# A change to a kernel

A Trainium2 kernel in raw Bass. Each change is traced through the code before it is run; then its result is given, and at the end why.

## The inputs

From the reference program:

~~~python
D_MODEL = 1024
BATCH = 1
SEQ = 512
DEPTH = 2
DEC_BATCH = 8
DEC_SEQ = 4
PAST_LEN = 2048
PAGE_SIZE = 128
N_EVEN = (DEPTH + 1) // 2
N_ODD = DEPTH // 2
EPS = 1e-6
D_FF = ((8 * D_MODEL // 3 + 255) // 256) * 256
POOL_WIDTH = D_MODEL // 4
POOL_WINDOWS = (2, 4, 8, 16)
POOL_GROUPS = len(POOL_WINDOWS)
POOL_GDIM = POOL_WIDTH // POOL_GROUPS
POOL_BUF = max(POOL_WINDOWS) - 1
ML_HEADS = 4
ML_WIDTH = D_MODEL - POOL_WIDTH
ML_DH = ML_WIDTH // ML_HEADS
ML_CHUNK = 64
FORGET_BIAS = 3.0
EVEN_IN = POOL_WIDTH + 4 * ML_WIDTH + 2 * ML_HEADS
NSA_HEADS = 12
HEAD_DIM = 64
NSA_WIDTH = NSA_HEADS * HEAD_DIM
KV_HEADS = 2
GQ = NSA_HEADS // KV_HEADS
KV_W = KV_HEADS * HEAD_DIM
CMP_STRIDE = 16
CMP_BLOCK = 2 * CMP_STRIDE
CMP_LEAD = CMP_BLOCK // CMP_STRIDE - 1
SEL_BLOCK = 64
RATIO = SEL_BLOCK // CMP_STRIDE
SEL_TOPN = 16
WINDOW = 512
Q_BLOCK = 64
CONV_CH = D_MODEL - NSA_WIDTH
CONV_K = 3
ODD_IN = NSA_WIDTH + 6 * KV_W + 3 * NSA_HEADS + 3 * CONV_CH
~~~

The reference program's inputs, by name, type and shape:

~~~text
x_prompt: float32 [1, 512, 1024]
x_sample: float32 [8, 4, 1024]
state_pool: float32 [1, 8, 15, 256]
state_mlstm_c: float32 [1, 8, 4, 192, 192]
state_mlstm_n: float32 [1, 8, 4, 192]
state_mlstm_m: float32 [1, 8, 4]
cache_nsa_kv: float32 [1, 160, 128, 4, 2, 64]
state_win_kv: float32 [1, 8, 512, 2, 2, 64]
state_conv: float32 [1, 8, 2, 256]
page_table: int32 [8, 16]
norm_g: float32 [2, 3, 1024]
final_g: float32 [1024]
w_ffn_in: float32 [2, 2, 1024, 5632]
w_ffn_out: float32 [2, 2, 2816, 1024]
w_in_even: float32 [1, 1024, 3336]
b_gate_even: float32 [1, 8]
w_pool: float32 [1, 4, 64, 64]
pool_scale: float32 [1, 256]
w_out_even: float32 [1, 1024, 1024]
w_in_odd: float32 [1, 1024, 2340]
cmp_pos_w: float32 [1, 2, 32]
cmp_w: float32 [1, 2, 64, 64]
cmp_b: float32 [1, 2, 64]
conv_w: float32 [1, 3, 256]
w_out_odd: float32 [1, 1024, 1024]
~~~

## The kernel

This version passes the check below. Parts that the changes do not touch are left out, as marked.

~~~python
from contextlib import ExitStack
import numpy as np
import concourse.bass as bass
from concourse import mybir
F32 = mybir.dt.float32
F32R = mybir.dt.float32r
I32 = mybir.dt.int32
ALU = mybir.AluOpType
ACT = mybir.ActivationFunctionType
AX = mybir.AxisListType
ds = bass.ds
D = 1024
NK = D // 128
SEQ = 512
NB = 8
NT = 4
TS = NB * NT
T = SEQ + TS
HALF = T // 2
SPLIT = SEQ - HALF
PAST = 2048
PAGE = 128
NPG = PAST // PAGE
# ... lines 24 to 29 left out
KTILES = 5
NH = 12
HD = 64
GQ = 6
NCP = SEQ // 16 - 1
NCS = PAST // 16 - 1
NBLK = PAST // 64 + 1
# ... lines 37 to 51 left out
def make_consts():
# ... lines 53 to 97 left out
    rs = np.where(real, sl[np.minimum(g * GQ + hq, NH - 1)], 1.0)
# ... lines 99 to 110 left out
    def take(self, *shape):
        n = int(np.prod(shape))
        assert self.at + n <= self.size, (self.at, n, self.size)
        v = self.tensor[:, self.at:self.at + n]
        self.at += n
        if len(shape) == 2:
            v = v.rearrange("p (a b) -> p a b", a=shape[0])
        if len(shape) == 3:
            v = v.rearrange("p (a b c) -> p a b c", a=shape[0], b=shape[1])
        return v
# ... lines 121 to 123 left out
    def after(self, ins):
        ins.then_inc(self.sem, 1)
        self.n += 1
        self.eng.wait_ge(self.sem, self.n + self.moving)
# ... lines 128 to 135 left out
def trunk(nc, x_prompt, x_sample, state_pool, state_mlstm_c, state_mlstm_n, state_mlstm_m,
# ... lines 137 to 142 left out
    with ctx:
# ... lines 144 to 148 left out
        A_SIZE, G_SIZE = 14080, 2 * NPG * 512
# ... lines 150 to 171 left out
        ps = ctx.enter_context(nc.psum_tensor("ps", [128, 8, 512], F32))
        def const(name, rows=128):
            a, n = CAT[name]
            return cst[0:rows, a:a + n]
        ident, ones = const("ident"), const("ones")
        gain = lambda r, c: vecs[:, 8 * r + c:8 * r + c + 1]
        V_POOL, V_CONV = 56, 58
# ... lines 179 to 270 left out
        def pe_ffn(pe, f, base):
# ... lines 272 to 330 left out
            pe.sem_inc(step_done, STEPS_FFN)
# ... lines 332 to 369 left out
        def dve_ffn(dve, f, base):
# ... lines 371 to 388 left out
            for p, (k0, n) in enumerate(PASSES):
# ... lines 390 to 392 left out
                for j in range(8, n):
                    up(UP_AT[p] + j, p, 0)
                    if j == n - 2:
                        dve.wait_ge(up_free, 24 * f + 2 + k0 + n - 1)
                        dve.sem_inc(down_free, 2)
                for c in range(NK):
                    m = DOWN_AT[p] + c
                    dve.wait_ge(part_done, PART * f + m + 1)
                    dve.scalar_tensor_tensor(out=halves(x[:, c]), in0=banks(down_bank(c, p)), scalar=0.5,
                                             in1=halves(x[:, c]), op0=ALU.mult, op1=ALU.add).then_inc(down_free, 1)
# ... lines 403 to 409 left out
        def dve_add(dve, q, base, per, scale):
            with dve.Fori(0, 2) as i:
                for u in range(2):
                    dve.wait_ge(step_done, base + per * (u + 1) + i * (2 * per))
                    for c in range(2):
                        xs = x[:, ds(i * 4 + 2 * u + c, 1)].rearrange("p a (s t) -> p (a s) t", s=2)
                        add = dve.scalar_tensor_tensor(out=xs, in0=banks(4 * u + 2 * c), scalar=scale,
                                                       in1=xs, op0=ALU.mult, op1=ALU.add)
                    add.then_inc(down_free, 1)
# ... lines 419 to 427 left out
        def pool_squares(po, r):
            for c in range(1, ADDS[r] + 1):
# ... lines 430 to 432 left out
                po.tensor_tensor(sq_sum, sq[0] if c == 1 else sq_sum, sq[c % 2], ALU.add).then_inc(acc_ready, 1)
# ... lines 434 to 456 left out
        def act_norm(act, r):
# ... lines 458 to 471 left out
            act.activation(halves(rinv), banks(MEAN_BANK[r]), ACT.Sqrt, bias=const("eps")).then_inc(rms_ready, 1)
# ... lines 473 to 480 left out
        def dve_norm(dve, r):
            if r in FFN_NORM:
# ... lines 483 to 486 left out
                dve.sem_inc(up_free, 2)
                dve.sem_inc(gated_ready, 2)
# ... lines 489 to 522 left out
        def flip(pe, out, in_):
            k, m = in_.shape[0], int(np.prod(in_.shape[1:]))
            if k == 128 and m == 128:
                return pe.transpose(out, in_, ident)
            return pe.matmul(out, in_, ident[0:k, 0:k], start=True, stop=True)
        def pe_load(pe):
            pe.wait_ge(inputs_in, 80)
            flip(pe, ps[:, 7, 0:64], gain_rows[0:64, :]).then_inc(x_flipped, 1)
# ... lines 531 to 581 left out
        A, G = Arena(arena_t, A_SIZE), Arena(pages_t, G_SIZE)
# ... lines 583 to 629 left out
        ein, wp_in, n_in, zeroed, gchain = (sem(n) for n in ("ein", "wp_in", "n_in", "zeroed", "gchain"))
# ... lines 631 to 654 left out
        c_stored, waited = sem("c_stored"), sem("waited")
# ... lines 656 to 716 left out
        def pool_even(po, C):
            po.wait_ge(down_free, DOWN_BASE[1])
            po.memset(wp_bd[:, :, :], 0.0).then_inc(zeroed, 1)
# ... lines 720 to 723 left out
            po.wait_ge(zeroed, 1)
# ... lines 725 to 730 left out
            po.memset(uep[:, :, 0:15], 0.0).then_inc(zeroed, 1)
            po.wait_ge(zeroed, 2)
# ... lines 733 to 766 left out
            for t in range(4):
                po.tensor_tensor(vw[:, t, :, 0:DH], vtok[:, t].rearrange("p (h e) -> p h e", h=H4),
                                 wkcol[:, t].unsqueeze(2).broadcast_to([128, H4, DH]), ALU.mult).then_inc(vw_ready, 1)
            po.tensor_scalar(vw[:, :, :, DH], wkcol[:, 0:4], 1.0, None, ALU.mult).then_inc(vw_ready, 1)
            for hd in range(H4):
# ... lines 772 to 778 left out
                if hd == 2:
                    po.wait_ge(s_done, 3 * H4)
                    po.memset(q_all, 0.0).then_inc(zeroed, 1)
# ... lines 782 to 823 left out
        def pe_even(pe):
# ... lines 825 to 857 left out
            def flip_gates():
# ... lines 859 to 868 left out
                flip(pe, ps[0:NB, 0, 64:68], drow[0:4, 96:104]).then_inc(cols_flip, 1)
# ... lines 870 to 893 left out
            pe.sem_inc(step_done, 7)
# ... lines 895 to 1087 left out
        def act_even(act):
            act.wait_ge(gf_ready, 3)
            act.activation(g_e[0:4], g_x[0:4], ACT.Exp).then_inc(gl_ready, 1)
            act.wait_ge(gl_ready, 1)
            act.activation(g_l[0:4], g_e[0:4], ACT.Ln, bias=1.0).then_inc(gl_ready, 1)
            act_even_split(act, 2)
            act.wait_ge(epart_done, 2)
            for c in range(2):
                for s, lo, hi, at in ((0, 0, HALF, 0), (1, 0, SPLIT, HALF)):
                    act.copy(uep[:, c, 15 + at:15 + at + hi - lo], ps[:, 4 + 2 * c + s, lo:hi]).then_inc(u_ready, 1)
                last = ps[:, 5 + 2 * c, SPLIT:HALF]
                act.copy(u_last[:, c, :], last)
                act.copy(ues[:, c, :, 15:15 + NT], last.rearrange("p (b t) -> p b t", b=NB)).then_inc(u_ready, 1)
            act.sem_inc(epart_out, 1)
# ... lines 1102 to 1108 left out
            for m in range(2, EPARTS):
# ... lines 1110 to 1131 left out
                if m == 3:
                    act.wait_ge(gate_rows, 4)
                    act.activation(drow[0:4, 64:104], drow[0:4, 64:104], ACT.Exp)
                    act.activation(g_wk[0:4], g_wk[0:4], ACT.Exp).then_inc(wk_ready, 1)
            act.wait_ge(ypool_done, 1)
            for c in range(2):
                act.activation(halves(mixed[:, c]), banks(2 * c), ACT.Copy,
                               scale=vecs[:, V_POOL + c:V_POOL + c + 1]).then_inc(ypool_ready, 1)
            def weights(hd):
# ... lines 1141 to 1145 left out
                for j in range(3):
                    o, n = OFF[j]
                    act.activation(w[:, o:o + n], ps[:, 6, 128 * j + 128:SEQ], ACT.Exp, bias=acol[:, j, hd:hd + 1],
                                   scale=-1.0).then_inc(w_ready, 1)
                act.activation(w[:, 0:512], w[:, 0:512], ACT.Exp, scale=-1.0).then_inc(w_ready, 1)
            def floor(hd):
# ... lines 1152 to 1154 left out
                act.activation(em, ps[:, 5, :], ACT.Exp, scale=-1.0).then_inc(em_ready, 1)
# ... lines 1156 to 1179 left out
            act.activation(em_s, ps[:, 2, 0:384].rearrange("p (c q t) -> p c q t", c=6, q=2)[:, :, 0, :], ACT.Exp,
                           scale=-1.0).then_inc(dact_ready, 1)
            act.wait_ge(zeroed, 3)
# ... lines 1183 to 1192 left out
            act.activation(wts[0:TS], wts[0:TS], ACT.Exp, scale=-1.0).then_inc(dact_ready, 1)
# ... lines 1194 to 1203 left out
        def dve_even(dve, C):
            dve.wait_ge(epart_done, 1)
            dve.wait_ge(ein, 64)
            dve.tensor_scalar(halves(g_i[0:4]), banks(0, 4), b_i[0:4], None, ALU.add).then_inc(gf_ready, 1)
            C.after(dve.tensor_copy(halves(g_f[0:4]), ps[32:36, 0:2, 0:HALF]))
            dve.tensor_scalar(g_f[0:4], g_f[0:4], b_f[0:4], None, ALU.add).then_inc(gf_ready, 1)
# ... lines 1210 to 1219 left out
            C.after(dve.tensor_tensor_scan(g_e[0:4, 0:SEQ], one, g_f[0:4, 0:SEQ], 0.0, ALU.mult, ALU.add))
            C.after(dve.tensor_copy(bs[:, :, 0], fs[:, :, 0]))
            for t in range(1, NT):
                C.after(dve.tensor_tensor(bs[:, :, t], bs[:, :, t - 1], fs[:, :, t], ALU.add))
# ... lines 1224 to 1231 left out
            C.after(dve.tensor_tensor(m, g_e[0:4], M, ALU.add))
# ... lines 1233 to 1239 left out
            dve.tensor_tensor(g_wk[0:4, SEQ:T].rearrange("p (b t) -> p b t", b=NB), as_,
                              Ms[:, :, 3].unsqueeze(2).broadcast_to([4, NB, NT]), ALU.subtract).then_inc(gate_rows, 1)
# ... lines 1242 to 1250 left out
            for q in range(2):
                dve.tensor_scalar(wkm[:, q], wkcol[:, 4], const("round_mask")[:, q:q + 1], None, ALU.mult)
            dve.tensor_tensor(wkb[0:TS], wkcol[0:TS, 4].unsqueeze(2).broadcast_to([TS, H4, NB]),
                              const("of_batch", TS).unsqueeze(1).broadcast_to([TS, H4, NB]), ALU.mult).then_inc(cols_ready, 1)
# ... lines 1255 to 1263 left out
            late, late_s = const("late"), const("late_s", TS)
# ... lines 1265 to 1280 left out
            for hd in range(H4):
# ... lines 1282 to 1294 left out
                for i, (c, a, b, _) in enumerate(pieces(hd)):
# ... lines 1296 to 1302 left out
            dve.tensor_tensor(qna.rearrange("p c (b t) -> p c b t", b=NB), aq.rearrange("p c (b t) -> p c b t", b=NB),
                              ps[:, 2, 384:432].rearrange("p (c b) -> p c b", c=6).unsqueeze(3).broadcast_to([128, 6, NB, NT]),
# ... lines 1305 to 1307 left out
            C.after(dve.tensor_tensor(wts[0:TS], row4(0), acol[0:TS, 4].unsqueeze(2).broadcast_to([TS, H4, TS]), ALU.subtract))
            dve.tensor_tensor(wts[0:TS], wts[0:TS], late_s.unsqueeze(1).broadcast_to([TS, H4, TS]), ALU.max
# ... lines 1310 to 1321 left out
            for n in range(NB * H4):
# ... lines 1323 to 1326 left out
                dve.scalar_tensor_tensor(out=c, in0=c, scalar=dec_s[0:EC, hd, b:b + 1], in1=ps[0:EC, 3 + b % 4, 0:2 * DH],
                                         op0=ALU.mult, op1=ALU.add).then_inc(cn_ready, 1)
            dve.wait_ge(dd_done, 3)
            for hd in range(H4):
                dve.scalar_tensor_tensor(out=nS[0:NB, hd], in0=nS[0:NB, hd], scalar=dec_b[0:NB, hd:hd + 1],
                                         in1=ps[0:NB, hd // 2, DH * (hd % 2):DH * (hd % 2) + DH],
                                         op0=ALU.mult, op1=ALU.add).then_inc(ddve_ready, 1)
# ... lines 1334 to 1337 left out
            dve.sem_inc(down_free, 2)
            dve_add(dve, 1, STEP_EOUT, 1, 1.0)
        A, G = Arena(arena_t, A_SIZE), Arena(pages_t, G_SIZE)
        SEGS = [(0, 0, HALF, 0), (1, 0, SPLIT, HALF)]
        kvtok = A.take(KTILES, 6 * 128)
        ktS, ktW = A.take(T), A.take(T)
        gts = A.take(KTILES, 3 * NH)
        yconv = A.take(2, T)
        oT = A.take(GQ, T)
        qB = A.take(NB, 64)
        cmp_a = A.take(2, 9)
# ... lines 1349 to 1355 stand in the diff
        half_ring = lambda i: ring[:, i, SLOT // 2:SLOT]
        NU = 8 * GQ
        qTp = A.take(GQ, SEQ)
        mn, rsum, coef = A.take(6, 2), A.take(4, 4), A.take(4, 4)
        mc, cc = A.take(2, 8), A.take(2, 8)
        bias = ns[:, 0:4 * SEQ].rearrange("p (u g k) -> p u g k", u=2, g=2)
        sc_p = ns[:, 4 * SEQ:4 * SEQ + 512].rearrange("p (u n) -> p u n", u=2)
        prob = [ring[:, i // 4, 1024 * (i % 4):1024 * (i % 4) + 1024].rearrange("p (g k) -> p g k", g=2) for i in range(6)]
        probT = [half_ring(1)[:, 1024 * i:1024 * i + 1024].rearrange("p (g k) -> p g k", g=2) for i in range(2)]
# ... lines 1365 to 1371 stand in the diff
        pre_k = A2.take(2, 2, 128)
        hflat = h[:, :, :].rearrange("p c t -> p (c t)")
        H = Arena(hflat, NK * T)
        pT = H.take(23, 128)
        preS, kcS, vcS = H.take(2, 256), H.take(2, 128), H.take(2, 128)
        sS, sW = ns[:, 0:PAST + TS], ns[:, PAST + TS:PAST + TS + 512 + TS]
        ktc = [half_ring(0)[:, 1024 * i:1024 * i + 1024].rearrange("p (b k) -> p b k", b=2) for i in range(2)]
        pages = pages_t[:, :].rearrange("p (b g n) -> p b g n", b=2, g=NPG)
        cvp, cvs = G.take(2, 2 + SEQ), G.take(2, NB, 2 + NT)
# ... lines 1381 to 1390 left out
        pre_done, pre_ready, kc_done, kc_ready, vc_ready = (sem(n) for n in (
            "pre_done", "pre_ready", "kc_done", "kc_ready", "vc_ready"))
# ... lines 1393 to 1400 left out
        selv_in, SELV_0 = c_in[0], 32 * NB
        selk_in_b = table_keys_in
        cmp_in_b, CMP_B0 = cp_stored, 32 * H4
        selv_in_b, SELV_B0 = c_stored, 16 * NB * H4
        qP_ready = sem("qP_ready")
        scs_done, negc_ready, expc_ready, pc_ready, imp_done = (sem(n) for n in (
            "scs_done", "negc_ready", "expc_ready", "pc_ready", "imp_done"))
        tk_done, ktc_ready, sk_done, sk_ready, new_done = (sem(n) for n in (
            "tk_done", "ktc_ready", "sk_done", "sk_ready", "new_done"))
        negs_ready, exps_ready, tp_done, pTa_ready, pTv_ready = (sem(n) for n in (
            "negs_ready", "exps_ready", "tp_done", "pTa_ready", "pTv_ready"))
        pvs_done, os_ready, ot_done = sem("pvs_done"), sem("os_ready"), sem("ot_done")
# ... lines 1413 to 1436 left out
                    v = slot(n, 8, 256)
                    at = i * 512 + 256 * u
                    load(sp, n, [(v[64 * g:64 * g + 64, 0:GQ], wh[g][:, :, ds(at, 256)]) for g in range(2)], i * 2)
                    sp.dma_start(v[:, GQ:8], wo[768:D].rearrange("(k p) n -> p k n", p=128)[:, :, ds(at, 256)]
                                 ).then_inc(oconv_in[n % 2], 16)
# ... lines 1442 to 1451 stand in the diff
                    lo, hi = max(0, 16 * (c - 1)), min(128, 16 * (c - 1) + 32)
                    j = lo - 16 * (c - 1)
                    po.dma_start(cmp_a[lo:hi, kv, c:c + 1],
                                 cmp_pos_w[0, kv, j:j + hi - lo].rearrange("(j o) -> j o", o=1)).then_inc(cm_in, 16)
                for g in range(2):
                    r = slice(64 * g, 64 * g + 64)
                    po.dma_start(cmp_bd[r, kv, r], cmp_w[0, kv]).then_inc(cm_in, 16)
            for g in range(2):
                r = slice(64 * g, 64 * g + 64)
                po.dma_start(k_bias[r], cmp_b[0, 0].rearrange("(d o) -> d o", o=1)).then_inc(cm_in, 16)
                po.dma_start(v_bias[:, r], cmp_b[0, 1:2, :].broadcast_to([128, HD])).then_inc(cm_in, 16)
# ... lines 1463 to 1467 left out
            po.dma_start(kv_rows_p[0, 0].rearrange("(t p) r g d -> p t (r g d)", p=128), kvtok[:, 0:4, 0:512]).then_inc(stored, 16)
            po.dma_start(kv_rows_s[0].rearrange("b t r g d -> (b t) (r g d)"), kvtok[0:TS, 4, 0:512]).then_inc(stored, 16)
            po.dma_start(win_p[0, 0].rearrange("(t p) r g d -> p t (r g d)", p=128), kvtok[:, 0:4, 512:768]).then_inc(stored, 16)
            for b in range(NB):
                po.dma_start(win_s[0, b, 508:512].rearrange("k r g d -> k (r g d)"),
                             kvtok[NT * b:NT * b + NT, 4, 512:768]).then_inc(stored, 16)
# ... lines 1474 to 1477 left out
            for c in range(2):
                tap = lambda j: vecs[:, V_CONV + 2 * j + c:V_CONV + 2 * j + c + 1]
                y, t = yconv[:, c], cv_t
                for o, tmp, e, w in ((y[:, 0:SEQ], t[:, 0:SEQ], cvp[:, c], SEQ),
# ... lines 1482 to 1484 left out
                    for j in (1, 2):
                        C.after(po.tensor_scalar(tmp, e[..., j:j + w], tap(j), None, ALU.mult))
                        C.after(po.tensor_tensor(o, o, tmp, ALU.add))
# ... lines 1488 to 1500 left out
            for i in range(1, LAST + 1):
# ... lines 1502 to 1511 left out
                for g in range(NPG):
                    load_page(po, page[g], 1, g, 384, 512, selv_in_b)
                page = page_next
        def pool_queries(po):
            def scale(s):
# ... lines 1517 to 1521 left out
            wide = lambda a: a.unsqueeze(2).broadcast_to([128, 8, 32])
# ... lines 1523 to 1530 left out
            for w in range(NU // 2):
# ... lines 1532 to 1534 left out
                for br in range(2):
                    scale(2 * w + br)
# ... lines 1537 to 1541 left out
        def load_page(eng, page, b, g, lo, hi, landed):
            eng.dma_start(pages[:, b, g, lo:hi],
# ... lines 1544 to 1549 left out
        def load_keys(sp):
            for s, n in ((crow_stored, 32), (conv_ready, 2), (pre_ready, 1), (kc_ready, 1), (vc_ready, 1), (table_keys_in, 16)):
                sp.wait_ge(s, n)
            for b in range(2):
                for g in range(NPG):
# ... lines 1555 to 1557 left out
                    load_page(sp, page, b, g, 384, 512, selv_in)
# ... lines 1559 to 1563 left out
            for i in range(1, LAST + 1):
# ... lines 1565 to 1573 left out
                for g in range(NPG):
                    load_page(sp, page[g], 0, g, 384, 512, selv_in)
# ... lines 1576 to 1578 left out
        PAGES = 16 * 2 * NPG
        HALF_PAGES = 16 * NPG
# ... lines 1581 to 1589 left out
        def pe_odd(pe):
# ... lines 1591 to 1620 left out
            for p in range(GQ):
# ... lines 1622 to 1634 left out
                if p % 3 == 2:
                    pe.sem_inc(step_done, 1)
# ... lines 1637 to 1656 left out
            pe.wait_ge(pre_ready, 1)
            pe.matmul(ps[:, 2, 0:32], cmp_bd[:, 0], pre_p[:, 0:32], start=True, stop=True)
            pe.matmul(ps[:, 3, 0:128], pre_p[:, 32:160], cmp_bd[:, 1], start=True, stop=True).then_inc(kc_done, 1)
# ... lines 1660 to 1676 left out
        def pe_queries(pe):
            def cmp_scores(p):
                if p >= 2:
                    pe.wait_ge(o_ready, p - 1)
                for g in range(2):
                    r = slice(64 * g, 64 * g + 64)
# ... lines 1683 to 1688 left out
            def cmp_flip(p):
                pe.wait_ge(cs_pool, 2 * p + 2)
                for g in range(2):
                    mm = pe.transpose(ps[:, 6 + p % 2, 256 + 128 * g:384 + 128 * g], sc_p[:, p % 2, 128 * g:128 * g + 128], ident)
                mm.then_inc(cs_flip, 1)
            def scores(s):
# ... lines 1695 to 1698 left out
                for g in range(2):
                    r = slice(64 * g, 64 * g + 64)
# ... lines 1701 to 1703 left out
            def flips(s):
                j = s % 8 // 2
                pe.wait_ge(scaled, 2 * s + 2)
                for g in range(2):
                    if s >= 1:
                        pe.wait_ge((pt_act, pt_dve)[g], s)
                    for t in range(j + 1):
                        mm = pe.transpose(ps[:, 4 + g, 128 * t:128 * t + 128], prob[s % 6][:, g, 128 * t:128 * t + 128], ident)
                    mm.then_inc(t_done, 1)
            def weigh(s):
# ... lines 1714 to 1725 left out
                for t in range(j + 1):
                    for g in range(2):
                        mm = pe.matmul(o[64 * g:64 * g + 64], kvtok[:, t, at + 64 * g:at + 64 * g + 64],
# ... lines 1729 to 1745 left out
        def pe_compress_pair(pe, i):
            pe.wait_ge(cmp_in, PAGES + i * HALF_PAGES)
            if i > 0:
                pe.wait_ge(cmp_in_b, CMP_B0 + i * HALF_PAGES)
            for kv in range(2):
                for r in range(5):
                    at = STRIP + 1 - 8 * r
                    for j in range(4 if r < 4 else 3):
                        mm = pe.matmul(ps[32 * j:32 * j + 32, 0, 256 * kv:256 * kv + 256], band[:, kv, at:at + 32],
                                       pages[:, :, 4 * j + r, 128 * kv:128 * kv + 128], start=(r == 0),
# ... lines 1756 to 1758 left out
            for kv in range(2):
                for b in range(2):
                    mm = pe.transpose(ps[:, 1, 256 * kv + 128 * b:256 * kv + 128 * b + 128], pre_k[:, kv, b], ident)
            mm.then_inc(pre_done, 1)
        def pe_pair(pe, i, last=False):
            row = lambda b: slice(64 * b, 64 * b + 64)
            pe.wait_ge(pair_free, i + 1)
            def flip_keys(c):
                if c == 0:
                    pe.wait_ge(selk_in, PAGES + i * HALF_PAGES)
                    if i > 0:
                        pe.wait_ge(selk_in_b, i * HALF_PAGES + 16)
# ... lines 1771 to 1774 left out
                for b in range(2):
                    for t in range(4):
                        src = pages[:, b, 4 * c + t, 256:384] if c < 4 else wst_[:, b, t, 0:128]
                        mm = pe.transpose(ps[:, (0, 6)[c % 2] + b, 128 * t:128 * t + 128], src, ident)
                mm.then_inc(tk_done, 1)
            pe.wait_ge(pre_ready, i + 2)
            pe.matmul(ps[:, 2, 0:256], cmp_bd[:, 0], preS[:, 0, :], start=True, stop=True)
            for b in range(2):
                mm = pe.matmul(ps[0:NCS, 3, 128 * b:128 * b + 128], preS[:, 1, 128 * b:128 * b + NCS], cmp_bd[:, 1],
# ... lines 1784 to 1788 left out
            for b in range(2):
                mm = pe.matmul(ps[row(b), 4, 0:NCS], qP[:, b], kcS[:, b, 0:NCS], start=True, stop=True)
            mm.then_inc(scs_done, 1)
            pe.wait_ge(vc_ready, i + 2)
            for c in range(5):
# ... lines 1794 to 1798 left out
                for b in range(2):
                    mm = pe.matmul(ps[row(b), 2 + c % 2, :], qP[:, b], ktc[c % 2][:, b], start=True, stop=True)
                mm.then_inc(sk_done, 1)
            for b in range(2):
                pe.matmul(ps[row(b), 5, 0:TS], qP[:, b], ktS[:, SEQ:T], start=True, stop=True)
# ... lines 1804 to 1841 stand in the diff
                for t in range(KTILES):
                    r = tok_tile(t)
                    act.copy(kvtok[0:r, t, 384 * u:384 * u + 384], ps[0:r, (5 * u + t) % 8, 0:384]).then_inc(kv_ready, 1)
            act.wait_ge(step_done, STEP_ODD + 3)
            act.activation(gts[:, 0:4].rearrange("p t n -> p (t n)"), ps[:, 7, 0:4 * 3 * NH], ACT.Sigmoid)
            act.activation(gts[0:TS, 4], ps[0:TS, 7, 4 * 3 * NH:5 * 3 * NH], ACT.Sigmoid).then_inc(gt_ready, 1)
# ... lines 1848 to 1851 left out
                act.copy(halves(cgT[:, c]), banks(4 + 2 * c)).then_inc(cg_ready, 1)
            s = HD ** -0.5
            for p in range(GQ):
                b = 4 + 2 * (p % 2)
                act.wait_ge(q_done, p + 1)
# ... lines 1857 to 1863 stand in the diff
                            ps[r, b + 1, SPLIT:HALF].rearrange("p (b t) -> p b t", b=NB), s).then_inc(q_ready, 1)
            act.wait_ge(ktf_done, 1)
            for kt, b in ((ktS, 4), (ktW, 6)):
                act.copy(kt[:, 0:SEQ], ps[:, b, :]).then_inc(kt_ready, 1)
                act.copy(kt[:, SEQ:T], ps[:, b + 1, 0:TS]).then_inc(kt_ready, 1)
# ... lines 1869 to 1872 left out
            act.copy(pre_p[:, 32:160].rearrange("p (j n) -> p j n", j=4),
                     ps[:, 1, 32:64].unsqueeze(1).broadcast_to([128, 4, 32])).then_inc(pre_ready, 1)
# ... lines 1875 to 1879 left out
            act.activation(kcT_p, ps[:, 2, 0:32], ACT.Identity, bias=k_bias).then_inc(kc_ready, 1)
            act_queries(act)
            act_pre(act, 0)
            with act.Fori(0, NB // 2 - 1) as i:
                act_pair(act, i)
            act_pair(act, NB // 2 - 1, last=True)
        def act_queries(act):
            def exps(s):
                n = 128 * (s % 8 // 2) + 128
                for g in range(2):
                    e = prob[s % 6][:, g, 0:n]
                    act.wait_ge(score_used, 2 * s + g + 1)
                    act.activation(e, e, ACT.Exp, bias=mn[:, s % 6, g:g + 1], scale=-1.0,
                                   accum_out=rsum[:, s // 2 % 4, 2 * (s % 2) + g:2 * (s % 2) + g + 1]).then_inc(exp_ready, 1)
            for s in range(NU + 5):
# ... lines 1895 to 1904 left out
                if q < GQ:
                    act.wait_ge(cs_pool, 2 * q + 1)
                    act.activation(sc_p[:, q % 2], sc_p[:, q % 2], ACT.Exp).then_inc(cs_exp, 1)
# ... lines 1908 to 1913 left out
        def act_pre(act, i):
            act.wait_ge(sums_done, i + 1)
            act.copy(pre_k.rearrange("p a b n -> p (a b n)"), ps[:, 0, :]).then_inc(sums_ready, 1)
            act.wait_ge(pre_done, i + 2)
            act.copy(preS.rearrange("p a n -> p (a n)"), ps[:, 1, :]).then_inc(pre_ready, 1)
        def act_pair(act, i, last=False):
            act.wait_ge(kc_done, i + 2)
            act.activation(kcS.rearrange("p b n -> p (b n)"), ps[:, 2, 0:256], ACT.Identity, bias=k_bias).then_inc(kc_ready, 1)
            for c in range(5):
                act.wait_ge(tk_done, i * 5 + c + 1)
                if c >= 2:
                    act.wait_ge(sk_done, i * 5 + c - 1)
                b = (0, 6)[c % 2]
# ... lines 1927 to 1941 stand in the diff
            dve.wait_ge(cg_ready, 2)
            for c in range(2):
                for s, lo, hi, at in SEGS:
                    dve.tensor_tensor(cvp[:, c, 2 + at:2 + at + hi - lo], cgT[:, c, at:at + hi - lo],
                                      ps[:, 2 * c + s, lo:hi], ALU.mult)
                C.after(dve.tensor_tensor(cvs[:, c, :, 2:2 + NT], cgT[:, c, SEQ:T].rearrange("p (b t) -> p b t", b=NB),
                                          ps[:, 2 * c + 1, SPLIT:HALF].rearrange("p (b t) -> p b t", b=NB), ALU.mult))
                dve.tensor_copy(cv_last[:, c].rearrange("p (b j) -> p b j", b=NB), cvs[:, c, :, NT:2 + NT]).then_inc(cu_ready, 1)
            dve.wait_ge(kc_done, 1)
            dve.wait_ge(cm_in, 16 * 27)
            dve.tensor_tensor(vc_p, ps[:, 3, 0:128], v_bias, ALU.add).then_inc(vc_ready, 1)
# ... lines 1953 to 1961 stand in the diff
            dve.sem_inc(down_free, 2)
            dve_add(dve, 4, STEP_OOUT, 1, 1.0)
        def dve_queries(dve, C):
            ns_ = const("neg_slope")
            slope = lambda p, g: ns_[:, GQ * g + p:GQ * g + p + 1]
            gates = lambda t: t.rearrange("p t (g i a) -> p t g i a", g=2, i=GQ)
            def biases(p):
                for g in range(2):
                    C.after(dve.tensor_scalar(bias[:, p % 2, g], const("dist"), slope(p, g), -1.0, ALU.mult, ALU.mult))
            def scores(s):
# ... lines 1972 to 1976 left out
                for g in range(2):
                    dve.tensor_tensor_reduce(out=prob[s % 6][:, g, 0:n], in0=bias[:, p % 2, g, SEQ - n:SEQ],
                                             in1=ps[:, 2 * (s % 2) + g, 0:n], scale=1.0, scalar=3e38,
                                             op0=ALU.add, op1=ALU.min, accum_out=mn[:, s % 6, g:g + 1]
# ... lines 1981 to 1989 left out
            def cmp_max(p):
                dve.wait_ge(cs_done, 2 * p + 2)
                for g in range(2):
                    at = slice(128 * g, 128 * g + 128)
                    C.after(dve.scalar_tensor_tensor(out=sc_p[:, p % 2, at], in0=const("dist_cmp"), scalar=slope(p, g),
                                                     in1=ps[:, 6 + p % 2, at], op0=ALU.mult, op1=ALU.subtract))
                C.after(dve.tensor_reduce(mc[:, p % 2], sc_p[:, p % 2].rearrange("p (j n) -> p j n", n=32), AX.X, ALU.max))
                dve.tensor_scalar(mc[:, p % 2], mc[:, p % 2], -1e20, None, ALU.max).then_inc(cs_stats, 1)
            def cmp_coef(p):
                c = cc[:, p % 2]
                dve.wait_ge(cs_exp, p + 1)
                C.after(dve.tensor_reduce(c, sc_p[:, p % 2].rearrange("p (j n) -> p j n", n=32), AX.X, ALU.add))
# ... lines 2002 to 2025 left out
        def dve_pair(dve, C, i):
            nsr = const("neg_slope_row")
            dve.tensor_scalar(qP, qB[:, ds(i * 2, 2)], 1.0, None, ALU.mult).then_inc(qP_ready, 1)
            dve.tensor_scalar(eP[0:TS], const("row_token", TS)[:, ds(i * 128, 128)], 1.0, None, ALU.mult).then_inc(qP_ready, 1)
# ... lines 2030 to 2036 stand in the diff
            C.after(dve.tensor_reduce(mx[:, 0:1], pc, AX.X, ALU.max))
            dve.tensor_scalar(mx[:, 0:1], mx[:, 0:1], -1e20, -1.0, ALU.max, ALU.mult).then_inc(negc_ready, 1)
            def evacuate(c):
                dve.wait_ge(sk_done, i * 5 + c + 1)
                b = ps[:, 2 + c % 2, :]
                if c < 4:
                    e = dve.scalar_tensor_tensor(
                        out=sS[:, 512 * c:512 * c + 512].rearrange("p (b k) -> p b k", b=8),
                        in0=const("dist_blk").unsqueeze(1).broadcast_to([128, 8, 64]), scalar=nsr,
                        in1=b.rearrange("p (b k) -> p b k", b=8), op0=ALU.mult, op1=ALU.add)
                else:
                    e = dve.scalar_tensor_tensor(out=sW[:, 0:512], in0=const("dist_win"), scalar=nsr, in1=b,
                                                 op0=ALU.mult, op1=ALU.add)
# ... lines 2050 to 2053 left out
            C.after(dve.tensor_scalar(rs[:, 0:1], rs[:, 0:1], 1e-30, None, ALU.max))
            C.after(dve.reciprocal(rs[:, 0:1], rs[:, 0:1]))
            dve.tensor_scalar(pc, pc, rs[:, 0:1], None, ALU.mult).then_inc(pc_ready, 1)
# ... lines 2057 to 2059 left out
            dn = const("dist_new")[:, ds(i * TS, TS)]
            dve.sem_inc(waited, 1)
            for s, at, b in ((sS, PAST, 0), (sW, 512, TS)):
                C.after(dve.scalar_tensor_tensor(out=s[:, at:at + TS], in0=dn, scalar=nsr, in1=ps[:, 5, b:b + TS],
                                                 op0=ALU.mult, op1=ALU.add))
# ... lines 2065 to 2080 stand in the diff
                dve.sem_inc(waited, 1)
                C.after(dve.match_replace(dst, top8, src, -3e38))
# ... lines 2083 to 2100 stand in the diff
                                             op0=ALU.mult, op1=ALU.add))
            dve.scalar_tensor_tensor(out=o_s, in0=ps[:, 6, 256:384], scalar=gs[:, 2:3], in1=o_s,
                                     op0=ALU.mult, op1=ALU.add).then_inc(os_ready, 1)
            dve.wait_ge(ot_done, i + 1)
            for b in range(2):
# ... lines 2106 to 2110 left out
            dve.sem_inc(pair_free, 1)
# ... lines 2112 to 2123 left out
        def _(po):
# ... lines 2125 to 2129 left out
            po.sem_inc(scratch_stored, 1)
# ... lines 2131 to 2134 left out
            po.sem_inc(scratch_stored, 1)
# ... lines 2136 to 2195 left out
def kernel(**inputs):
# ... lines 2197 to 2206 left out
    for i, shape in enumerate(_OUTS):
# ... lines 2208 to 2211 left out
~~~

## The check

Each version is built for the chip and then run in the instruction-level simulator with its race detector on. The run must end, and the outputs must be finite and agree with the reference within bounds. A version can fail by a data race, a semaphore race, a deadlock, NaN or inf, wrong values, a read of memory that it has not written, or a refusal by the build. The simulator fills memory that was never written with NaN and refuses most reads of bytes that still belong to an earlier tile.

## Change 1, to the kernel above

~~~diff
--- before.py
+++ after.py
@@ -1349,7 +1349,7 @@
         cmp_bd = A.take(2, 128)
         k_bias, v_bias = A.take(1), A.take(128)
         kcT_p, vc_p = A.take(32), A.take(128)
-        imp, score, score2, top8 = A.take(132), A.take(NBLK), A.take(NBLK), A.take(8)
+        score, score2, top8 = A.take(NBLK), A.take(NBLK), A.take(8)
         blk_add = A.take(NBLK)
         mx, rs, gs = A.take(3), A.take(3), A.take(3)
         A_TAIL = A.at
@@ -1365,7 +1365,8 @@
         ptC = h[:, 0, 0:512].rearrange("p (u n) -> p u n", u=2)
         A2 = Arena(arena_t, A_SIZE)
         A2.at = A_TAIL
-        qP, eP, g36, pcS = A2.take(2, 64), A2.take(128), A2.take(NH, 3), A2.take(128)
+        qP, eP, g36, pcS = A2.take(2, 64), A2.take(128), A2.take(NH, 3), A2.take(4 * NBLK)
+        mx_s, rs_s = A2.take(2), A2.take(4)
         o_s = A2.take(128)
         STRIP = 32
         band = A2.take(2, STRIP + 9 + STRIP)
@@ -1442,10 +1443,10 @@
         oconv_in = [sem("oconv_in_0"), sem("oconv_in_1")]
         def pool_odd(po, C):
             po.wait_ge(h_ready, NK * 5)
-            for z in (cmp_a[:, :, :], cmp_bd[:, :, :], qB[:, :, :], imp[:, :], cvp[:, :, 0:2]):
+            for z in (cmp_a[:, :, :], cmp_bd[:, :, :], qB[:, :, :], cvp[:, :, 0:2]):
                 mz = po.memset(z, 0.0)
                 mz.then_inc(zeroed, 1)
-            po.wait_ge(zeroed, 8)
+            po.wait_ge(zeroed, 7)
             n = 0
             for kv in range(2):
                 for c in range(9):
@@ -1804,38 +1805,51 @@
                 pe.matmul(ps[row(b), 5, TS:2 * TS], qP[:, b], ktW[:, SEQ:T], start=True, stop=True)
             pe.matmul(ps[:, 5, 64:64 + 3 * NH], eP[0:TS, :], gts[0:TS, 4, :], start=True, stop=True).then_inc(new_done, 1)
             pe.wait_ge(pc_ready, i + 1)
-            pe.matmul(ps[:, 4, 128:128 + NCS], const("same_query"), pcS[:, 0:NCS], start=True, stop=True).then_inc(imp_done, 1)
+            pe.matmul(ps[:, 7, 0:4 * NBLK], const("same_query"), pcS, start=True, stop=True).then_inc(imp_done, 1)
             if not last:
                 pe_compress_pair(pe, i + 1)
-                pe.wait_ge(pre_ready, i + 3)
-            pe.wait_ge(exps_ready, i * 2 + 2)
-            for t in range(16):
-                pe.transpose(ps[:, t // 4, 128 * (t % 4):128 * (t % 4) + 128], sS[:, 128 * t:128 * t + 128], ident)
+            pe.wait_ge(exps_ready, i * 5 + 1)
             for t in range(4):
                 pe.transpose(ps[:, 4, 128 * t:128 * t + 128], sW[:, 128 * t:128 * t + 128], ident)
-            flip(pe, ps[0:TS, 5, 128:256], sS[:, PAST:PAST + TS])
-            flip(pe, ps[0:TS, 5, 256:384], sW[:, 512:512 + TS])
-            flip(pe, ps[0:NCS, 5, 0:128], pcS[:, 0:NCS]).then_inc(tp_done, 1)
-            pe.wait_ge(pTa_ready, i * 3 + 3)
-            pe.wait_ge(pTv_ready, i * 4 + 4)
-            pe.wait_ge(selv_in, SELV_0 + PAGES + i * HALF_PAGES)
-            if i > 0:
-                pe.wait_ge(selv_in_b, SELV_B0 + i * HALF_PAGES)
+            flip(pe, ps[0:NCS, 5, 0:128], pcS[:, 1:1 + NCS])
+            flip(pe, ps[0:TS, 5, 256:384], sW[:, 512:512 + TS]).then_inc(tp_done, 1)
+            if not last:
+                pe.wait_ge(pre_ready, i + 3)
+            for c in range(4):
+                pe.wait_ge(exps_ready, i * 5 + c + 2)
+                for t in range(4):
+                    mm = pe.transpose(ps[:, c, 128 * t:128 * t + 128], sS[:, 512 * c + 128 * t:512 * c + 128 * t + 128], ident)
+                if c == 3:
+                    mm = flip(pe, ps[0:TS, 5, 128:256], sS[:, PAST:PAST + TS])
+                mm.then_inc(tp_done, 1)
+            pe.wait_ge(pTv_ready, i * 6 + 3)
+            pe_pair_values(pe, i)
+            pe.wait_ge(os_ready, i + 1)
+            pe.transpose(ps[:, 7, 0:128], o_s[:, :], ident).then_inc(ot_done, 1)
+        def pe_pair_values(pe, i):
+            row = lambda b: slice(64 * b, 64 * b + 64)
             for b in range(2):
                 pe.matmul(ps[row(b), 6, 0:128], pT[0:NCS, 20, row(b)], vcS[0:NCS, b], start=True, stop=True)
-            for t in range(17):
-                for b in range(2):
-                    lhs, rhs = (pT[:, t, row(b)], pages[:, b, t, 384:512]) if t < 16 else \
-                        (pT[0:TS, 21, row(b)], kvtok[0:TS, 4, 384:512])
-                    pe.matmul(ps[row(b), 6, 128:256], lhs, rhs, start=(t == 0), stop=(t == 16))
             for t in range(5):
                 for b in range(2):
                     lhs, rhs = (pT[:, 16 + t, row(b)], wst_[:, b, t, 128:256]) if t < 4 else \
                         (pT[0:TS, 22, row(b)], kvtok[0:TS, 4, 640:768])
-                    mm = pe.matmul(ps[row(b), 6, 256:384], lhs, rhs, start=(t == 0), stop=(t == 4))
+                    pe.matmul(ps[row(b), 6, 256:384], lhs, rhs, start=(t == 0), stop=(t == 4))
+            pe.wait_ge(selv_in, SELV_0 + PAGES + i * HALF_PAGES)
+            if i > 0:
+                pe.wait_ge(selv_in_b, SELV_B0 + i * HALF_PAGES)
+            for t in range(17):
+                if t in (0, 4):
+                    pe.wait_ge(pTv_ready, i * 6 + 4 + t // 4)
+                if t in (8, 12):
+                    pe.wait_ge(pTa_ready, i * 2 + t // 4 - 1)
+                if t == 16:
+                    pe.wait_ge(pTv_ready, i * 6 + 6)
+                for b in range(2):
+                    lhs, rhs = (pT[:, t, row(b)], pages[:, b, t, 384:512]) if t < 16 else \
+                        (pT[0:TS, 21, row(b)], kvtok[0:TS, 4, 384:512])
+                    mm = pe.matmul(ps[row(b), 6, 128:256], lhs, rhs, start=(t == 0), stop=(t == 16))
             mm.then_inc(pvs_done, 1)
-            pe.wait_ge(os_ready, i + 1)
-            pe.transpose(ps[:, 7, 0:128], o_s[:, :], ident).then_inc(ot_done, 1)
         def act_odd(act):
             for u in range(2):
                 act.wait_ge(step_done, STEP_ODD + u + 1)
@@ -1857,7 +1871,7 @@
                 act.mul(qTp[:, p, 0:HALF], ps[:, b, 0:HALF], -s).then_inc(q_ready, 1)
                 act.mul(qTp[:, p, HALF:SEQ], ps[:, b + 1, 0:SPLIT], -s).then_inc(q_ready, 1)
                 if p == 0:
-                    act.wait_ge(zeroed, 8)
+                    act.wait_ge(zeroed, 7)
                 for g in range(2):
                     r = slice(64 * g, 64 * g + 64)
                     act.mul(qB[r, :, 32 * g + 4 * p:32 * g + 4 * p + NT],
@@ -1927,15 +1941,18 @@
                 act.copy(ktc[c % 2], ps[:, b:b + 2, :]).then_inc(ktc_ready, 1)
                 if c == 1:
                     act.wait_ge(negc_ready, i + 1)
-                    act.activation(pcS[:, 0:NCS], pcS[:, 0:NCS], ACT.Exp, bias=mx[:, 0:1],
+                    act.activation(pcS[:, 1:1 + NCS], pcS[:, 1:1 + NCS], ACT.Exp, bias=mx[:, 0:1],
                                    accum_out=rs[:, 0:1]).then_inc(expc_ready, 1)
-            for k, (s, m) in enumerate(((sW, 2), (sS, 1))):
-                act.wait_ge(negs_ready, i * 2 + k + 1)
-                act.activation(s, s, ACT.Exp, bias=mx[:, m:m + 1], accum_out=rs[:, m:m + 1]).then_inc(exps_ready, 1)
-                if k == 0 and not last:
-                    act_pre(act, i + 1)
-            act.wait_ge(tp_done, i + 1)
-            for b in range(3):
+            act.wait_ge(negs_ready, i * 2 + 1)
+            act.activation(sW, sW, ACT.Exp, bias=mx[:, 2:3], accum_out=rs[:, 2:3]).then_inc(exps_ready, 1)
+            if not last:
+                act_pre(act, i + 1)
+            act.wait_ge(negs_ready, i * 2 + 2)
+            for c in range(4):
+                e = sS[:, 512 * c:512 * c + 512 + (TS if c == 3 else 0)]
+                act.activation(e, e, ACT.Exp, bias=mx[:, 1:2], accum_out=rs_s[:, c:c + 1]).then_inc(exps_ready, 1)
+            for b in range(2, 4):
+                act.wait_ge(tp_done, i * 5 + b + 2)
                 act.copy(pT[:, 4 * b:4 * b + 4].rearrange("p t q -> p (t q)"), ps[:, b, :]).then_inc(pTa_ready, 1)
         def dve_odd(dve, C):
             dve.wait_ge(step_done, STEP_ODD + 4)
@@ -1953,9 +1970,12 @@
             dve_queries(dve, C)
             dve.wait_ge(o_ready, GQ)
             C.after(dve.memset(band, 0.0))
+            C.after(dve.memset(pcS, 0.0))
+            C.after(dve.memset(pcS[:, 0:1], 1e30))
+            C.after(dve.memset(pcS[:, NCS + 1:NCS + 2], 1e30))
             C.after(dve.tensor_copy(band[:, :, STRIP:STRIP + 9], cmp_a))
             dve.sem_inc(pair_free, 1)
-            per = 28
+            per = 26
             with dve.Fori(0, NB // 2) as i:
                 C.loop(i, per, lambda: dve_pair(dve, C, i))
             C.skip(per * (NB // 2 - 1))
@@ -2030,7 +2050,7 @@
             dve.wait_ge(kc_done, i + 2)
             dve.tensor_tensor(vcS[0:NCS], ps[0:NCS, 3, 0:256].rearrange("p (b n) -> p b n", b=2),
                               v_bias[0:NCS].unsqueeze(1).broadcast_to([NCS, 2, 128]), ALU.add).then_inc(vc_ready, 1)
-            pc = pcS[:, 0:NCS]
+            pc = pcS[:, 1:1 + NCS]
             dve.wait_ge(scs_done, i + 1)
             C.after(dve.scalar_tensor_tensor(out=pc, in0=const("dist_cmp_s")[:, 0:NCS], scalar=nsr, in1=ps[:, 4, 0:NCS],
                                              op0=ALU.mult, op1=ALU.add))
@@ -2065,16 +2085,14 @@
             C.after(dve.tensor_tensor(g36, ps[:, 5, 64:64 + 3 * NH].rearrange("p (h c) -> p h c", c=3),
                                       const("row_head").unsqueeze(2).broadcast_to([128, NH, 3]), ALU.mult))
             C.after(dve.tensor_reduce(gs, g36.rearrange("p h c -> p c h"), AX.X, ALU.add))
+            C.after(dve.tensor_reduce(mx_s[:, 1:2], sS[:, PAST:PAST + TS], AX.X, ALU.max))
             dve.wait_ge(sk_ready, i * 5 + 5)
             C.after(dve.tensor_reduce(mx[:, 2:3], sW, AX.X, ALU.max))
             dve.tensor_scalar(mx[:, 2:3], mx[:, 2:3], -1.0, None, ALU.mult).then_inc(negs_ready, 1)
             dve.wait_ge(imp_done, i + 1)
-            C.after(dve.tensor_copy(imp[:, 1:1 + NCS], ps[:, 4, 128:128 + NCS]))
-            four = imp.rearrange("p (b r) -> p b r", r=4)
-            C.after(dve.tensor_reduce(score[:, 0:NBLK - 1], four[:, 0:NBLK - 1], AX.X, ALU.add))
+            four = ps[:, 7, 0:4 * NBLK].rearrange("p (b r) -> p b r", r=4)
+            C.after(dve.tensor_reduce(score, four, AX.X, ALU.add))
             C.after(dve.tensor_tensor(score[:, 0:NBLK - 1], score[:, 0:NBLK - 1], four[:, 1:NBLK, 0], ALU.add))
-            C.after(dve.memset(score[:, 0:1], 1e30))
-            C.after(dve.memset(score[:, NBLK - 2:NBLK], 1e30))
             for src, dst in ((score, score2), (score2, score)):
                 dve.sem_inc(waited, 1)
                 C.after(dve.max(top8, src))
@@ -2083,18 +2101,25 @@
             C.after(dve.tensor_scalar(score2, score, -1e38, -1e30, ALU.is_gt, ALU.mult))
             C.after(dve.tensor_tensor(blk_add, score2, const("blk_base"), ALU.add))
             sb_ = sS[:, 0:PAST].rearrange("p (b k) -> p b k", k=64)
-            C.after(dve.tensor_tensor(sb_, sb_, blk_add[:, 0:NBLK - 1].unsqueeze(2).broadcast_to([128, NBLK - 1, 64]), ALU.add))
-            C.after(dve.tensor_reduce(mx[:, 1:2], sS, AX.X, ALU.max))
-            dve.tensor_scalar(mx[:, 1:2], mx[:, 1:2], -1.0, None, ALU.mult).then_inc(negs_ready, 1)
-            dve.wait_ge(exps_ready, i * 2 + 2)
+            dve.sem_inc(waited, 1)
+            C.after(dve.tensor_tensor_reduce(out=sb_, in0=sb_,
+                                             in1=blk_add[:, 0:NBLK - 1].unsqueeze(2).broadcast_to([128, NBLK - 1, 64]),
+                                             scale=1.0, scalar=-3e38, op0=ALU.add, op1=ALU.max, accum_out=mx_s[:, 0:1]))
+            dve.tensor_scalar(mx[:, 1:2], mx_s[:, 0:1], mx_s[:, 1:2], -1.0, ALU.max, ALU.mult).then_inc(negs_ready, 1)
+            dve.wait_ge(tp_done, i * 5 + 1)
+            dve.tensor_copy(pT[:, 16:20].rearrange("p t q -> p (t q)"), ps[:, 4, :]).then_inc(pTv_ready, 1)
+            dve.tensor_copy(pT[0:NCS, 20], ps[0:NCS, 5, 0:128]).then_inc(pTv_ready, 1)
+            dve.tensor_copy(pT[0:TS, 22], ps[0:TS, 5, 256:384]).then_inc(pTv_ready, 1)
+            for c in range(2):
+                dve.wait_ge(tp_done, i * 5 + c + 2)
+                dve.tensor_copy(pT[:, 4 * c:4 * c + 4].rearrange("p t q -> p (t q)"), ps[:, c, :]).then_inc(pTv_ready, 1)
+            dve.wait_ge(tp_done, i * 5 + 5)
+            dve.tensor_copy(pT[0:TS, 21], ps[0:TS, 5, 128:256]).then_inc(pTv_ready, 1)
+            dve.wait_ge(exps_ready, i * 5 + 5)
+            C.after(dve.tensor_reduce(rs[:, 1:2], rs_s, AX.X, ALU.add))
             C.after(dve.tensor_scalar(rs[:, 1:3], rs[:, 1:3], 1e-30, None, ALU.max))
             C.after(dve.reciprocal(rs[:, 1:3], rs[:, 1:3]))
             C.after(dve.tensor_tensor(gs[:, 1:3], gs[:, 1:3], rs[:, 1:3], ALU.mult))
-            dve.wait_ge(tp_done, i + 1)
-            dve.tensor_copy(pT[:, 12:16].rearrange("p t q -> p (t q)"), ps[:, 3, :]).then_inc(pTv_ready, 1)
-            dve.tensor_copy(pT[:, 16:20].rearrange("p t q -> p (t q)"), ps[:, 4, :]).then_inc(pTv_ready, 1)
-            dve.tensor_copy(pT[0:NCS, 20], ps[0:NCS, 5, 0:128]).then_inc(pTv_ready, 1)
-            dve.tensor_copy(pT[0:TS, 21:23].rearrange("p t q -> p (t q)"), ps[0:TS, 5, 128:384]).then_inc(pTv_ready, 1)
             dve.wait_ge(pvs_done, i + 1)
             C.after(dve.tensor_scalar(o_s, ps[:, 6, 0:128], gs[:, 0:1], None, ALU.mult))
             C.after(dve.scalar_tensor_tensor(out=o_s, in0=ps[:, 6, 128:256], scalar=gs[:, 1:2], in1=o_s,
~~~

### Trace

1. Hunks, in order.
   - `imp` is dropped from A, so `A_TAIL` falls by 132.
   - `pcS` grows from 128 to `4 * NBLK` = 132 columns. `mx_s` and `rs_s` are new in A2.
   - The `zeroed` waits in `pool_odd` and `act_odd` go from 8 to 7.
   - In `pe_pair` the importance matmul moves from bank 4 to bank 7. The sW transposes come first, then sS in four chunks, with `tp_done` raised per part. The value matmuls move to `pe_pair_values`.
   - ACT exponentiates sS in chunks, and copies only banks 2 and 3 to `pT`.
   - DVE sets `pcS` borders before the loop, `per` becomes 26, scores come from PSUM, a fused add and max is used, and the `pT` copies are rearranged.

2. Is 7 the right value for `zeroed`? `pool_even` ends at 3 and the tuple now has four memsets, so 3 + 4 = 7. Both waits agree.

3. Does A2 growth land on live bytes? A2 starts at `A_TAIL`, where `qTp` (3072 columns) also starts. `pcS` sits at offsets 292 to 423, `mx_s` and `rs_s` at 424 to 429, and `band` now at 558. All of these lie in `qTp`. The new memsets follow `dve.wait_ge(o_ready, GQ)`, as the `band` memset does. The new extents total a few columns, well short of the space released by `qTp`.

4. Do the borders reproduce the forced blocks? NCS = 127 and NBLK = 33. Column 0 is 1e30, columns 1 to 127 hold probabilities, column 128 (`NCS + 1`) is 1e30, and 129 to 131 are 0. The reduction makes blocks 0 and 32 large. The addition of `four[:, 1:NBLK, 0]` gives block 31 column 128, so it is large too. The removed lines forced 0, 31 and 32. A sum over same-query rows stays far under the fp32 limit. The pair loop writes only `pcS[:, 1:1 + NCS]`, so the borders survive all four trips. The coefficients of `same_query` are not printed.

5. Does `C.loop` still count right? Removed `C.after` calls are the `imp` copy, two score memsets and the full sS maximum, which makes 4. Added are the `mx_s[:, 1:2]` reduction and the `rs_s` reduction, which makes 2. 28 − 4 + 2 = 26, equal to `per`.

6. Semaphore counts per pair:
   - `exps_ready`: 1 for sW and 4 for sS, so 5. PE waits `i*5+1`, then `i*5+2` to `i*5+5`; DVE waits `i*5+5`.
   - `tp_done`: 1 + 4 = 5. DVE waits +1, +2, +3, +5; ACT waits `b + 2` = +4 and +5.
   - `pTv_ready`: 3 + 2 + 1 = 6. PE waits +3, +4 (t=0), +5 (t=4) and +6 (t=16).
   - `pTa_ready`: 2. PE waits `8//4-1` = 1 at t=8 and 2 at t=12.
   With i = 0, 1 and 3 the bases 0, 5, 15 and 0, 6, 18 match. The last pair skips `act_pre` and the compress call together. No circular wait shows: the sW transposes need only the first exp, and sS exps need only `negs_ready`.

7. Are the sums and maxima complete? The fused reduction covers columns 0 to 2047 and `mx_s[:, 1:2]` covers the 32 new ones; `tensor_scalar` takes the larger and negates it. Chunks are 512, 512, 512 and 544 columns, totalling 2080. `rs_s` is read only after `exps_ready` reaches `i*5+5`. The fused operation has its inputs in SBUF, with a broadcast second operand.

8. Bank 7 for importance: ACT reads banks 6 and 7 for key chunk 3. The PE's scores of key chunk 3 consume `ktc` before `pc_ready`, though the exact PE wait stands in left-out lines. DVE reads bank 7 after `imp_done`, and the next PE write there follows `os_ready`. Each DVE operation has one PSUM tensor input. This closes as far as printed.

9. Banks 0 to 3 for sS: `act_pre` reads banks 0 and 1, covered by `pre_ready, i + 3`. The last DVE evacuations of banks 2 and 3 precede `negs_ready`, hence the sS exps, hence the transposes. Within the stage, DVE reads bank c only after its own `tp_done`, while PE moves to bank c + 1.

10. Bank 5 is the remaining case. PE writes `ps[0:NCS, 5, 0:128]` and `ps[0:TS, 5, 256:384]`, then raises `tp_done` to `i*5+1`. DVE waits for that and reads both with `dve.tensor_copy(pT[0:NCS, 20], ps[0:NCS, 5, 0:128])` and the copy into `pT[0:TS, 22]`. Later, at c = 3, PE runs `flip(pe, ps[0:TS, 5, 128:256], sS[:, PAST:PAST + TS])`, again bank 5, partitions 0 to 31.
   What keeps that write behind the two DVE reads? Between them PE waits on `pre_ready` (ACT) and `exps_ready` +2 to +5 (ACT). ACT's sS exps wait on `negs_ready, i * 2 + 2`, which DVE raises before those copies. ACT waits on nothing DVE raises after them. The first PE wait on `pTv_ready` stands after the c = 3 flip. So no chain runs from the reads to the write.

11. Do disjoint columns excuse it? The bytes 128:256 do not overlap the bytes read. The Trainium skill on PSUM says a TensorE write against a VectorE read of one bank and quadrant collides even at disjoint columns, and asks for guarding by bank. In the removed code every bank 5 write came before the single `tp_done`, so the DVE read after all of them. The opening is new, and it exists at i = 0.
    In ordinary timing the four ACT exps take longer than three small copies, so an actual overlap is unlikely. The fault depends on the detector judging order by bank.

12. Bank 6: groups open one after another on disjoint columns, and finished groups keep their data when bits clear. DVE reads after `pvs_done`, on the final matmul. `selv_in` is still waited on before pages are used. The window values in `wst_` were covered by `tk_done` waits partly left out.

13. Arithmetic, counts and layouts hold. The one unordered pair is PE's late bank 5 flip against DVE's copies from bank 5, quadrant 0. The forecast is a data race of the bank-conflict kind, with doubt left over whether disjoint bytes that seldom overlap in time are reported.

Verdict before the run: it fails with a data race (chance of passing: 36 in 100).

### Result

The version failed with a data race.

~~~text
PsumBankConflict: PSUM bank conflict (core 0): PE WRITE(ps) and the earlier DVE READ(ps) both use PSUM bank 5, partitions 0-31, and nothing orders them: the earlier instruction is DVE instruction #1171 and engine PE is only synchronized with DVE instructions through #1168.
Prior Instruction I-21659 : DVE TensorCopy out=[dt.float32@h_set+2816:[[4352, 32], [1, 128]]] in=[dt.float32@ps_set+2816:[[4096, 32], [1, 128]]]  update:S[pTv_ready]++1
Current Instruction I-14487 :  PE Matmult out=[dt.float32@ps_set+2688:[[4096, 32], [1, 128]]] in=[dt.float32@cst_set:[[2923, 128], [1, 128]], dt.float32@ns_set+2048:[[2720, 128], [1, 32]]] start_tensor_calc=True stop_tensor_calc=True tile_size=(128, 32) tile_position=(0, 0)  update:S[tp_done]++1
~~~

## Trying a fix

Steps 10 and 11 found this. DVE #1171 is the copy into `pT[0:TS, 22]` (2816 = 22 * 128); PE is synchronized only through #1168. The late bank 5 flip at `c == 3` needs `pTv_ready` at `i * 6 + 3` first.

~~~diff
--- before.py
+++ after.py
@@ -1821,4 +1821,5 @@
                     mm = pe.transpose(ps[:, c, 128 * t:128 * t + 128], sS[:, 512 * c + 128 * t:512 * c + 128 * t + 128], ident)
                 if c == 3:
+                    pe.wait_ge(pTv_ready, i * 6 + 3)
                     mm = flip(pe, ps[0:TS, 5, 128:256], sS[:, PAST:PAST + TS])
                 mm.then_inc(tp_done, 1)
~~~

The wait covers the bank 4 copy and the first two bank 5 copies of the pair. DVE needs only `tp_done` at `i * 5 + 1` for them, which PE raised earlier, so no circle forms. No count or space changes. The remaining risk is a second fault that this one hid, in left-out waits or in the rearranged reads of banks 0 to 3 and 7; the printed lines show none. Chance of passing: 88 in 100.

The patched version passed the check.

The run confirms that the added wait cures the fault; the patched version was not run on a chip. It puts both bank 5 reads before the late flip and keeps the whole change. It gives up the overlap of that flip with the copies, and holds back the last `tp_done`, on which ACT's bank 3 copy also waits. The older wait on the same count, after the loop, is now redundant; moving it up would have served as well.

## Why change 1 failed

Two engines that use one PSUM bank and the same 32 partitions must be ordered, even at disjoint columns, by the message and by the Trainium skill on PSUM. Before the change, one `tp_done` stood after every bank 5 write of the stage, so no PE write to that bank in that stage was left unordered with the DVE reads that it released. On a chip an overlap in time would collide and could return wrong data; not run.

The trace in hindsight. Steps 10 and 11 decided it, naming the flip, the copies and the missing wait. The result settles step 11's doubt: the detector judges order by bank, not by bytes or timing.

Step 6 is false in "sS exps need only `negs_ready`": for pairs other than the last, `act_pre` stands ahead of them with waits on `sums_done` and `pre_done`. The same holds for "the sW transposes need only the first exp": the PE issues them after the importance matmul's wait on `pc_ready` and, except in the last pair, after `pe_compress_pair`. No cycle follows, and the patched version ran to its end.

Step 9 is false in "DVE reads bank c only after its own `tp_done`" for c = 2 and 3: ACT copies those two banks.

Step 12 names the wrong semaphore for `wst_`: `tk_done` is raised by the PE's own key transposes and waited on by ACT, so it is not the wait that holds the PE's value matmuls behind the load of the window values. A PE wait for that load could only stand in the left-out lines.

The recounted 7, 26, 5, 6, 2 and offsets 292, 424 and 558 hold. Step 8 rested partly on left-out waits, and step 11's "unlikely" overlap was a timing guess.

To carry over. When one completion signal over several PSUM writes is split so that reading can begin early, check that every later TensorE write to the same bank and quadrant is ordered against those reads, whichever columns it uses.
